# A change to a kernel

A Trainium2 kernel in raw Bass. Each change is traced through the code before it is run; then its result is given, and at the end why.

## The inputs

From the reference program:

~~~python
D_MODEL = 1024
BATCH = 1
SEQ = 1024
DEPTH = 1
DEC_BATCH = 8
DEC_SEQ = 16
PAST_LEN = 512
CHUNK = 64
RMS_EPS = 1e-6
L2_EPS = 1e-6
A_HEADS = 8
A_HEAD_DIM = 64
A_WIDTH = A_HEADS * A_HEAD_DIM
A_PREV_CHUNKS = 8
A_REACH = A_PREV_CHUNKS * CHUNK
A_BAND = A_REACH + CHUNK
MAX_REL = 128
B_HEADS = 4
B_DK = 128
B_DV = 128
B_KW = B_HEADS * B_DK
B_VW = B_HEADS * B_DV
B_CONV_CH = 2 * B_KW + B_VW
CONV_WIDTH = 4
D_FF = 4 * D_MODEL
IN_SPLIT_SIZES = (A_WIDTH, A_WIDTH, A_WIDTH, B_CONV_CH, B_VW, B_HEADS, B_HEADS, D_MODEL, D_MODEL)
IN_COLS = sum(IN_SPLIT_SIZES)
kernel_name = "hybrid_chunkband_attn_gated_deltanet_step"
_drawn_inputs = setup_inputs
def setup_inputs(seed: int = 0) -> dict:
    key = jax.random.key(seed)
    ks = jax.random.split(key, 24)
    f32 = jnp.float32
    cache_len = min(A_REACH, PAST_LEN)
    def nrm(k, shape, scale):
        return jax.random.normal(k, shape, f32) * scale
    def gain(k, shape):
        return 1.0 + 0.02 * jax.random.normal(k, shape, f32)
    return {
        'x_prompt': nrm(ks[0], (BATCH, SEQ, D_MODEL), 1.0),
        'x_sample': nrm(ks[1], (DEC_BATCH, DEC_SEQ, D_MODEL), 1.0),
        'cache_attn_k': nrm(ks[2], (DEPTH, DEC_BATCH, cache_len, A_HEADS, A_HEAD_DIM), 1.0),
        'cache_attn_v': nrm(ks[3], (DEPTH, DEC_BATCH, cache_len, A_HEADS, A_HEAD_DIM), 1.0),
        'state_conv': nrm(ks[4], (DEPTH, DEC_BATCH, CONV_WIDTH - 1, B_CONV_CH), 1.0),
        'state_delta': nrm(ks[5], (DEPTH, DEC_BATCH, B_HEADS, B_DK, B_DV), B_DK ** -0.5),
        'norm_mix_pre': gain(ks[6], (DEPTH, D_MODEL)),
        'w_in': nrm(ks[7], (DEPTH, D_MODEL, IN_COLS), D_MODEL ** -0.5),
        'rel_bias': nrm(ks[8], (DEPTH, A_HEADS, 2 * MAX_REL + 1), 0.2),
        'conv_w': nrm(ks[9], (DEPTH, CONV_WIDTH, B_CONV_CH), CONV_WIDTH ** -0.5),
        'a_log': jnp.log(jax.random.uniform(ks[10], (DEPTH, B_HEADS), f32, 1.0, 16.0)),
        'dt_bias': nrm(ks[11], (DEPTH, B_HEADS), 0.1),
        'delta_norm_w': gain(ks[12], (DEPTH, B_DV)),
        'w_proj_a': nrm(ks[13], (DEPTH, A_WIDTH, D_MODEL), A_WIDTH ** -0.5),
        'w_proj_b': nrm(ks[14], (DEPTH, B_VW, D_MODEL), B_VW ** -0.5),
        'w_out': nrm(ks[15], (DEPTH, D_MODEL, D_MODEL), D_MODEL ** -0.5),
        'norm_mix_post': gain(ks[16], (DEPTH, D_MODEL)),
        'norm_mlp_pre': gain(ks[17], (DEPTH, D_MODEL)),
        'w_up': nrm(ks[18], (DEPTH, D_MODEL, D_FF), D_MODEL ** -0.5),
        'w_down': nrm(ks[19], (DEPTH, D_FF, D_MODEL), D_FF ** -0.5),
        'norm_mlp_post': gain(ks[20], (DEPTH, D_MODEL)),
    }
def setup_inputs(seed=0):
    import zlib
    import numpy as np
    out = dict(_drawn_inputs(seed))
    spreads = {}
    factors = {'dt_bias': 3.915,
     'delta_norm_w': 37.28,
     'norm_mix_post': 10.265,
     'norm_mlp_pre': 37.399,
     'norm_mlp_post': 64.425,
     'rel_bias': 6.114,
     'cache_attn_k': 3.377}
    for name, (base, spread) in spreads.items():
        noise = np.random.default_rng([zlib.crc32(name.encode()), seed]).standard_normal(out[name].shape)
        drawn = base * np.exp(spread * noise) if base else spread * noise
        out[name] = __import__('jax').numpy.asarray(drawn.astype(out[name].dtype))
    for name, factor in factors.items():
        out[name] = (out[name] * factor).astype(out[name].dtype)
    return out
~~~

## The kernel

This version passes the check below. Parts that the changes do not touch are left out, as marked.

~~~python
import math
from contextlib import ExitStack
import concourse.bass as bass
from concourse import mybir
ALU = mybir.AluOpType
ACT = mybir.ActivationFunctionType
AX = mybir.AxisListType
F32 = mybir.dt.float32
F32R = mybir.dt.float32r
P = 128
D = 1024
DC = D // P
# ... lines 13 to 51 left out
def weight_pipe(env, tag, memory):
    w = Env()
    w.raw, w.hi, w.lo = memory
    w.landed = sems(env, tag, *[f"w_landed{i}" for i in range(WRING)])
# ... lines 56 to 60 left out
def load_slab(sp, w, i, s, src):
    sp.wait_ge(w.lo_made, 2 * i + s + 1)
    sp.dma_start(w.raw[s][:, :, :], src).then_inc(w.landed[s], 16)
def split_hi(act, w, i, s, last=None):
    act.wait_ge(w.landed[s], 16 * i + 16)
# ... lines 66 to 82 left out
def stage_norm_in(env):
    nc, I = env.nc, env.inp
# ... lines 85 to 90 left out
    with ExitStack() as c:
# ... lines 92 to 125 left out
        def split_low(eng, g):
            eng.wait_ge(hi_made, g + 1)
            eng.tensor_tensor(out_of(env.x_lo, g), h[:, g % HRING, :, :],
# ... lines 129 to 131 left out
        def _(sp):
# ... lines 133 to 137 left out
            for t in range(1, NT):
                sp.dma_start(x[:, t, :], xp[t] if t < NPT else xs).then_inc(xl[t], 16)
                if t in SLAB_AT:
                    n = SLAB_AT.index(t)
                    sp.dma_start(w.raw[n][:, :, :], w_in[:, :, n * P:(n + 1) * P]).then_inc(w.landed[n], 16)
# ... lines 143 to 155 left out
        def _(act):
            act.wait_ge(const, 1)
            for t in range(NT):
# ... lines 159 to 169 left out
                if t - 1 in SLAB_AT:
                    split_hi(act, w, 0, SLAB_AT.index(t - 1))
# ... lines 172 to 198 left out
        def _(pool):
# ... lines 200 to 216 left out
            for t in range(NT):
                split_low(pool, 2 * t)
                if t + 1 in SLAB_AT:
                    split_lo(pool, w, 0, SLAB_AT.index(t + 1))
# ... lines 221 to 258 left out
def stage_in_proj(env):
    nc, I = env.nc, env.inp
    with ExitStack() as c:
# ... lines 262 to 266 left out
        ORDER = ([(i, "out") for i in (0, 1, 2)] + [(6, "conv"), (3, "out"), (7, "conv"), (4, "out"), (8, "conv"), (5, "out")]
                 + [x for n in (9, 10, 11) for x in ((n, "conv"), (n + 5, "out"))]
                 + [(i, "z") for i in (12, 13)] + [(i, "out") for i in range(17, sum(NSLAB) // 2)])
        KIND = [kind for _, kind in ORDER]
        def count(i, *kinds):
            return sum(kind in kinds for kind in KIND[:i])
# ... lines 273 to 287 left out
        row_bank = c.enter_context(nc.psum_tensor("i_rows", [P, 512], F32))
        ab_row = staged("i_ab_row", [P, T])
        strips = staged("i_strips", [P, 2 * HB])
        at_, sp_m, sp_e = (staged(f"i_{name}", [P, 2 * NT, 2]) for name in ("at", "sp_m", "sp_e"))
        pab_bank = c.enter_context(nc.psum_tensor("i_pab", [P, 512], F32))
        pab = pab_bank[:, 0:4 * NT * HB].rearrange("p (n c) -> p n c", c=2 * HB)
        rows = (row_bank, pab_bank, row_bank)
        block = c.enter_context(nc.Block())
        NA, NZ = 3 * AW // P, COL_Z // P
        NS = sum(NSLAB)
        w_in = I["w_in"].rearrange("l (c p) n -> p (l c) n", p=P)
        HALF = NS // 2
        CREDIT = env.credit
        S0, S1 = 3, HALF - 1
        NM, NE = 9, 10
        SKIP = S1 - S0
        sprod, sev, usum, uhi_made, ulo_made, x_dve, x_act = sems(
            env, "i", "seven_products", "seven_read", "w_sums", "w_sums_hi", "w_sums_lo", "x_sums_dve", "x_sums_act")
        at = (nc.sbuf_base + 31) // 32 * 32
        def low(name, shape):
            nonlocal at
            t, plain_ = (nc.alloc_sbuf_tensor_at(name + tag, shape, dt, offset=at)[:, :, :] for tag, dt in (("", F32R), ("_sum", F32)))
            at += 4 * math.prod(shape[1:])
            return t, plain_
        G0, G1, G2 = (slice(g * TG, (g + 1) * TG) for g in range(NTG))
        H0, H1 = slice(0, DC // 2), slice(DC // 2, DC)
        x_part = {name: [x[:, h, g] for x in (env.x_hi, env.x_lo)]
                  for name, h, g in (("11", H0, G0), ("12", H0, G1), ("21", H1, G0), ("22", H1, G1))}
        T_, T_sum = {}, {}
        for k in (3, 1, 2):
            T_[k], T_sum[k] = zip(*[low(f"i_t{k}_{kind}", [P, DC // 2, TG]) for kind in ("hi", "lo")])
        T_[4] = x_part["12"]
        T_sum[4] = [nc.alloc_sbuf_tensor_at(f"i_t4_{kind}_sum", [P, DC, T], F32, offset=env.x_at + 4 * DC * T * n)[:, H0, G1]
                    for n, kind in enumerate(("hi", "lo"))]
        X = {1: x_part["11"], 2: x_part["21"], 3: x_part["22"], 4: T_[4], 5: T_[1], 6: T_[2], 7: T_[3]}
        TSUM = {3: (x_part["22"], x_part["12"], ALU.subtract), 1: (x_part["12"], x_part["11"], ALU.subtract),
                2: (T_[3], x_part["11"], ALU.add), 4: (T_[2], x_part["21"], ALU.subtract)}
        U, U_sum = {}, {}
        for k in (7, 5, 6, 3):
            (hi, _), (lo, U_sum[k]) = (low(f"i_u{k}_{kind}", [P, DC // 2, P]) for kind in ("hi", "lo"))
            U[k] = (hi, lo)
        w11, w12, w21, w22 = (w.raw[s_][:, h, :] for s_ in range(2) for h in (H0, H1))
        USUM = {7: (w11, w21, ALU.subtract), 5: (w21, w22, ALU.add), 6: (U_sum[5], w11, ALU.subtract),
                3: (w12, U_sum[6], ALU.subtract)}
        UORDER = (7, 5, 6, 3)
        PORDER = ("a", 1, 2, "b", 4, 6, 7, 5, 3)
        assert at <= nc.sbuf_usable_end
        at = env.arena + 2 * 4 * T
        R, R_sum = zip(*[low(f"i_again_{kind}", [P, DC // 2, TG]) for kind in ("hi", "lo")])
        RESTORE_AT = S1 - 3
        X_STEPS = ((1, 0, 0, ((3, 0),)), (1, 0, 1, ((3, 1),)), (1, 0, 2, ((3, 2),)), (1, 1, 0, ((1, 0),)),
                   (1, 1, 1, ((3, 3),)), (1, 1, 2, ((1, 1),)), (2, 0, 0, ((1, 2),)), (2, 0, 1, ((2, 0),)),
                   (2, 0, 2, ((1, 3),)), (2, 1, 0, ((2, 1), (2, 2))), (2, 1, 1, ((2, 3), (4, 0), (4, 1), (4, 2))),
                   (2, 1, 2, ((4, 3),)))
        x_order = [todo for *_, steps in X_STEPS for todo in steps]
        X_TOTAL = {k: x_order.index((k, 2)) + 1 for k in TSUM}
        X_READY = {k: x_order.index((t, 3)) + 1 if t else 1 for k, t in ((4, 4), (5, 1), (6, 2), (7, 3), (3, None))}
        bank = {"a": row_bank, 1: pab_bank, 2: ps[0], "b": ps[1], 4: ps[2], 6: ps[3], 7: ps[4], 5: ps[5], 3: ps[1]}
        def cols(i, s):
            n = 2 * ORDER[i][0] + s
            first = n * P if n < NSLAB[0] else COL_GATE + (n - NSLAB[0]) * P
            return slice(first, first + P)
        def rows_of(i, s):
            n = 2 * ORDER[i][0] + s
            return slice(n * P, n * P + P)
        def seven(i, p):
            return sprod, NM * (i - S0) + p
        def read(i, e):
            return sev, NE * (i - S0) + e
        @block.sync
        def _(sp):
            for i in range(1, HALF):
                if i > S0:
                    sp.wait_ge(usum, 4 * (min(i, S1) - S0))
                for s in range(2):
                    load_slab(sp, w, i, s, w_in[:, :, cols(i, s)])
            qkv_end = 1 + max(i for i in range(HALF) if ORDER[i][0] < NA // 2)
            for s in range(2):
                sp.wait_ge(sent[s], 16 * count(qkv_end, "out"))
            sp.wait_ge(*seven(S1 - 1, NM))
# ... lines 368 to 378 stand in the diff
            for i in range(1, HALF):
                split_lo(pool, w, i, 0)
                if i != S0:
                    split_lo(pool, w, i, 1)
                if not S0 <= i < S1:
# ... lines 384 to 395 stand in the diff
                    w_sum_lo(i, k)
        @block.scalar
        def _(act):
            def slab_hi(i, s):
                if i <= S0:
                    split_hi(act, w, i, s)
                elif i <= S1:
                    split_hi(act, w, i, s, seven(i - 1, 2 * s + 3))
                else:
                    split_hi(act, w, i, s, (prod, NTG * (2 * (i - SKIP) + s + 1)))
            def x_sum_hi(k):
                act.wait_ge(x_dve, X_TOTAL[k])
                act.activation(T_[k][0], T_sum[k][1], ACT.Copy).then_inc(x_act, 1)
            def w_sum_hi(i, k):
                act.wait_ge(usum, 4 * (i - S0) + UORDER.index(k) + 1)
                act.activation(U[k][0], U_sum[k], ACT.Copy).then_inc(uhi_made, 1)
            def whole(i, s):
                if S0 <= i < S1:
                    act.wait_ge(*read(i, 10 - 2 * s))
                else:
                    at = i if i < S0 else i - SKIP
                    act.wait_ge(free, 3 * (2 * at + s) + 3 + CREDIT)
            def store(i, s):
                whole(i, s)
                act.dma_start(env.proj[rows_of(i, s), :], st[s][:, :]).then_inc(sent[s], 16)
            def silu(i, s):
                n = 2 * count(i, "conv", "z") + s
                if KIND[i] == "conv":
                    act.wait_ge(conv_c, n + 1)
                else:
                    whole(i, s)
                act.activation(y[s][:, :], y[s][:, :], ACT.Silu).then_inc(silued, 1)
                act.wait_ge(silued, n + 1)
                act.dma_start(env.proj[rows_of(i, s), :], y[s][:, :]).then_inc(y_sent[s], 16)
            for s in range(2):
                split_hi(act, w, 1, s)
                store(0, s)
            act.wait_ge(tail, 2)
            act.activation(env.beta[:, :, :], env.ab[:, :, 1, :], ACT.Sigmoid).then_inc(gact, 1)
            act.activation(env.alog[:, :], env.alog[:, :], ACT.Exp).then_inc(gact, 1)
            act.wait_ge(gated, 3)
            act.activation(sp_e[:, :, :], sp_e[:, :, :], ACT.Exp, scale=-1.0).then_inc(gact, 1)
            act.wait_ge(gact, 3)
            act.activation(sp_e[:, :, :], sp_e[:, :, :], ACT.Ln, bias=1.0).then_inc(gact, 1)
            slab_hi(2, 0)
            store(1, 0)
            x_sum_hi(3)
            slab_hi(2, 1)
            store(1, 1)
            x_sum_hi(1)
            slab_hi(3, 0)
            store(2, 0)
            x_sum_hi(2)
            for k in UORDER:
                w_sum_hi(S0, k)
            slab_hi(3, 1)
            x_sum_hi(4)
            store(2, 1)
            for i in range(S0, S1):
                before = i > S0 and KIND[i - 1] != "out"
                slab_hi(i + 1, 0)
                if before:
                    silu(i - 1, 0)
                slab_hi(i + 1, 1)
                more = i + 1 < S1
                if more:
                    w_sum_hi(i + 1, 7)
                    w_sum_hi(i + 1, 5)
                if before:
                    silu(i - 1, 1)
                if KIND[i] == "out":
                    store(i, 1)
                if more:
                    w_sum_hi(i + 1, 6)
                if KIND[i] == "out":
                    store(i, 0)
                if more:
                    w_sum_hi(i + 1, 3)
                if i == RESTORE_AT + 1:
                    act.wait_ge(x_dve, len(x_order) + 3)
                    act.activation(R[0], R_sum[1], ACT.Copy).then_inc(x_act, 1)
            for i in range(S1, HALF):
                for s in range(2):
                    if i + 1 < HALF:
                        slab_hi(i + 1, s)
                    store(i, s)
            act.wait_ge(env.v_in, 16)
            act.wait_ge(env.qk_in, 32)
        @block.vector
        def _(dve):
            dve.sem_inc(free, CREDIT)
            for s in range(2):
                dve.memset(rp[s][:, 0:CW - 1], 0.0).then_inc(halo, 1)
            dve.tensor_reduce(strips[:, :], env.ident[:, :].rearrange("p (j c) -> p c j", j=4)[:, 0:2 * HB, :], AX.X, ALU.add
                              ).then_inc(ab_read, 1)
            def copied(i, s, g):
                at = i if i < S0 else i - SKIP
                if g == 0 and i:
                    dve.wait_ge(sent[s], 16 * count(i, "out"))
                dve.wait_ge(prod, 3 * (2 * at + s) + g + 1 + CREDIT)
                dve.tensor_copy(st[s][:, g * TG:(g + 1) * TG], ps[3 * s + g][:, 0:TG]).then_inc(free, 1)
            for s in range(2):
                for g in range(NTG):
                    copied(0, s, g)
            for g in range(NTG):
                dve.wait_ge(ab_rows, g + 1)
                dve.tensor_copy(ab_row[:, g * TG:(g + 1) * TG], rows[g][:, 0:TG]).then_inc(ab_read, 1)
            dve.wait_ge(ab_made, 1)
            for x in range(2):
                part = slice(64 * x, 64 * x + 64)
                src = pab[part, :, :].rearrange("i n (k q x) -> i x n k q", k=2, x=2)
                dve.tensor_copy(env.ab[part, :, :, :], src[:, x, :, :, :]).then_inc(tail, 1)
            dve.wait_ge(tail, 2)
            steps = 0
            def step(ins):
                nonlocal steps
                ins.then_inc(gated, 1)
                steps += 1
                dve.wait_ge(gated, steps)
            step(dve.tensor_tensor(at_[:, :, :], env.ab[:, :, 0, :], bc(env.dtb[:, :], 1, 2 * NT), ALU.add))
            step(dve.tensor_scalar(sp_m[:, :, :], at_[:, :, :], 0.0, None, ALU.max))
            step(dve.scalar_tensor_tensor(out=sp_e[:, :, :], in0=sp_m[:, :, :], scalar=2.0, in1=at_[:, :, :],
                                          op0=ALU.mult, op1=ALU.subtract))
            dve.wait_ge(gact, 4)
            step(dve.tensor_tensor(sp_m[:, :, :], sp_m[:, :, :], sp_e[:, :, :], ALU.add))
            step(dve.tensor_scalar(sp_m[:, :, :], sp_m[:, :, :], -1.0, None, ALU.mult))
            step(dve.tensor_tensor(env.g[:, :, :], sp_m[:, :, :], bc(env.alog[:, :], 1, 2 * NT), ALU.mult))
            sums = 0
            def sum_step(one, two, op, out, out_sum, n, made):
                nonlocal sums
                if n < 2:
                    dve.wait_ge(x_dve, sums) if sums else None
                    dve.tensor_tensor(out_sum[n], one[n].bitcast(F32), two[n].bitcast(F32), op).then_inc(x_dve, 1)
                elif n == 2:
                    dve.wait_ge(x_dve, sums)
                    dve.tensor_tensor(out_sum[1], out_sum[0], out_sum[1], ALU.add).then_inc(x_dve, 1)
                else:
                    dve.wait_ge(x_act, made)
                    dve.tensor_tensor(out[1], out_sum[1], out[0].bitcast(F32), ALU.subtract).then_inc(x_dve, 1)
                sums += 1
            for i, s, g, todo in X_STEPS:
                copied(i, s, g)
                for k, n in todo:
                    sum_step(*TSUM[k], T_[k], T_sum[k], n, tuple(TSUM).index(k) + 1)
            def restore(n):
                if n == 0:
                    dve.wait_ge(conv_c, 2 * count(HALF, "conv"))
                    dve.wait_ge(y_sent[0], env.proj_sent[2][1])
                sum_step(T_[1], x_part["11"], ALU.add, R, R_sum, n, len(TSUM) + 1)
            hist = CW - 1
            def part_of(i, s, g):
                if KIND[i] == "conv":
                    return rp[s][:, hist + g * TG:hist + (g + 1) * TG]
                return (st if KIND[i] == "out" else y)[s][:, g * TG:(g + 1) * TG]
            def y_free(i, s):
                k = count(i, "conv", "z")
                if k:
                    dve.wait_ge(y_sent[s], 16 * k)
            def last_group(i, s):
                dve.wait_ge(*seven(i, 3 * s + 1))
                src = bank["ab"[s]]
                if KIND[i] != "conv":
                    if KIND[i] == "out":
                        dve.wait_ge(sent[s], 16 * count(i, "out"))
                    else:
                        y_free(i, s)
                    dve.tensor_copy(part_of(i, s, 2), src[:, 0:TG]).then_inc(sev, 1)
                    return
                cc = 2 * count(i, "conv") + s
                rest = TP - 2 * TG
                if cc >= 2:
                    dve.wait_ge(conv_c, 2 * count(i, "conv"))
                dve.tensor_copy(rs[s][:, :, 0:hist], env.state_t[:, cc, :].rearrange("p (b w) -> p b w", w=hist)
                                ).then_inc(conv_in, 1)
                dve.tensor_copy(rp[s][:, hist + 2 * TG:hist + TP], src[:, 0:rest]).then_inc(conv_in, 1)
                dve.tensor_copy(rs[s][:, :, hist:], src[:, rest:TG].rearrange("p (b t) -> p b t", t=TS)
                                ).then_inc(sev, 1)
            def first_product(i):
                dve.wait_ge(*seven(i, 2))
                dve.tensor_copy(part_of(i, 0, 0), bank[1][:, 0:TG]).then_inc(sev, 1)
            def groups(i):
                def m(k):
                    return bank[k][:, 0:TG]
                c11, c12, c21, c22 = (part_of(i, s, g) for s in range(2) for g in range(2))
                dve.wait_ge(*seven(i, 6))
                dve.wait_ge(*read(i, 2))
                dve.tensor_tensor(c12, c11, m(6), ALU.add).then_inc(sev, 1)
                dve.wait_ge(*read(i, 4))
# ... lines 584 to 598 stand in the diff
                dve.wait_ge(conv_in, 2 * n + 2)
                dve.wait_ge(halo, 2)
                dve.tensor_copy(env.conv_tail[:, n, 0:hist], rp[s][:, TP:TP + hist]).then_inc(tail, 1)
                dve.tensor_copy(env.conv_tail[:, n, hist:].rearrange("p (b w) -> p b w", w=hist),
                                rs[s][:, :, TS:TS + hist]).then_inc(tail, 1)
                y_free(i, s)
                for j in range(CW):
                    for half in range(2):
                        if half == 0:
                            o, v = y[s][:, 0:TP], rp[s][:, j:j + TP]
                        else:
                            o = y[s][:, TP:].rearrange("p (b t) -> p b t", t=TS)
                            v = rs[s][:, :, j:j + TS]
                        wj = env.convw[:, j, n:n + 1]
                        if j == 0:
                            ins = dve.tensor_scalar(o, v, wj, None, ALU.mult)
                        else:
                            dve.wait_ge(conv_y, 6 * n + 2 * (j - 1) + half + 1)
                            ins = dve.scalar_tensor_tensor(out=o, in0=v, scalar=wj, in1=o,
                                                           op0=ALU.mult, op1=ALU.add)
                        if j < CW - 1:
                            ins.then_inc(conv_y, 1)
                        elif half == 1:
                            ins.then_inc(conv_c, 1)
            for i in range(S0, S1):
                before = i > S0 and KIND[i - 1] == "conv"
                if before:
                    convolved(i - 1, 0)
                last_group(i, 0)
                first_product(i)
                last_group(i, 1)
                if before:
                    convolved(i - 1, 1)
                groups(i)
                if i == RESTORE_AT:
                    for n in range(3):
                        restore(n)
                if i == RESTORE_AT + 1:
                    restore(3)
            for i in range(S1, HALF):
                for s in range(2):
                    for g in range(NTG):
                        copied(i, s, g)
        @block.tensor
        def _(pe):
            pe.wait_ge(ab_land, 16)
            for g in range(NTG):
                if g == 2:
                    pe.wait_ge(ab_read, 2)
                for k in range(2 * DC):
                    part = (env.x_lo, env.x_hi)[k // DC]
                    last = pe.matmul(rows[g][32 * (k % 4):32 * (k % 4) + 32, 0:TG], wab[:, k % DC, :],
                                     part[:, k % DC, g * TG:(g + 1) * TG].bitcast(F32), start=k < 4, stop=k >= 2 * DC - 4)
                last.then_inc(ab_rows, 1)
            pe.wait_ge(ab_read, NTG + 1)
            for n in range(2 * NT):
                first = TP + 64 * n if n < 2 else 64 * (n - 2)
                for x in range(2):
                    last = pe.matmul(pab[64 * x:64 * x + 64, n, :], ab_row[:, first:first + 64],
                                     strips[:, :], start=True, stop=True)
            last.then_inc(ab_made, 1)
            def plain(i, at):
                for s in range(2):
                    pe.wait_ge(w.lo_made, 2 * i + s + 1 + WRING)
                    for g in range(NTG):
                        pe.wait_ge(free, 3 * (2 * at + s) + g + 1)
                        tokens = slice(g * TG, (g + 1) * TG)
                        if i < S0 or g != 1:
                            last = slab_products(pe, w, s, env.x_hi, env.x_lo, ps[3 * s + g][:, 0:TG], range(DC), tokens)
                        else:
                            n = 0
                            for c in range(DC):
                                x_hi, x_lo = [R[x][:, c, :] if c < DC // 2 else (env.x_hi, env.x_lo)[x][:, c, tokens] for x in range(2)]
                                for a, b in ((w.lo, x_hi), (w.hi, x_lo), (w.hi, x_hi)):
                                    last = pe.matmul(ps[3 * s + g][:, 0:TG], a[s][:, c, :], b, start=n == 0, stop=n == 3 * DC - 1)
                                    n += 1
                        last.then_inc(prod, 1)
            def block(w_hi, w_lo, x, out):
                n = 0
                for c in range(DC // 2):
# ... lines 679 to 682 left out
            def bank_free(i, k):
# ... lines 684 to 687 left out
                elif i > S0:
                    if k in last:
                        pe.wait_ge(*read(i - 1, last[k]))
                elif k in first:
                    pe.wait_ge(free, CREDIT + 6 * (S0 - 1) + first[k])
            for i in range(1, S0):
                plain(i, i)
            pe.wait_ge(tail, 2)
            for i in range(S0, S1):
                for s, mine in ((0, ((1, H0), (2, H1))), (1, ((4, H1),))):
# ... lines 698 to 700 left out
                    for k, part in mine:
                        bank_free(i, k)
                        if k == 4 and i == S0:
                            pe.wait_ge(x_dve, X_READY[k])
                        block(w.hi[s][:, part, :], w.lo[s][:, part, :], X[k], bank[k])
                for k in (6, 7, 5, 3):
                    pe.wait_ge(ulo_made, 4 * (i - S0) + UORDER.index(k) + 1)
                    if i == S0 and k != 3:
# ... lines 709 to 711 left out
            pe.wait_ge(*read(S1 - 1, NE))
            pe.wait_ge(x_dve, len(x_order) + 4)
            for i in range(S1, HALF):
                plain(i, i - SKIP)
def stage_attention(env):
    nc, I, O_ = env.nc, env.inp, env.out
# ... lines 718 to 735 left out
    with ExitStack() as c:
# ... lines 737 to 766 left out
        S = c.enter_context(nc.psum_tensor("a_S", [P, 1536], F32))
# ... lines 768 to 794 left out
        def scale(eng, u):
            x = s[u % SR][:, 0:keys_of(u)[2] * P if prompt(u) else KEYS]
            return eng.tensor_scalar(x, x, rinv[:, u % SR:u % SR + 1], None, ALU.mult)
# ... lines 798 to 863 left out
        def _(pool):
# ... lines 865 to 875 left out
            for k, L in enumerate((64, TS)):
# ... lines 877 to 891 left out
            for k, s in enumerate(LEVELS):
# ... lines 893 to 914 left out
        def pre_read(eng, n, copy, sem):
            kind, t = PRE[n]
            eng.wait_ge(pre_made, n + 1)
# ... lines 918 to 1052 left out
        def _(pe):
            for n, (kind, t) in enumerate(PRE):
# ... lines 1055 to 1171 left out
def stage_delta(env):
    nc, I, O_ = env.nc, env.inp, env.out
    L = 64
# ... lines 1175 to 1186 left out
    def scan_places(g):
# ... lines 1188 to 1190 left out
        for i, n in enumerate(ns):
# ... lines 1192 to 1219 left out
    def schedule():
        out = [("grp", 0, "decay"), ("grp", 0, "sums"), ("grp", 0, "cols")]
        for g, mine in enumerate(GROUPS):
# ... lines 1223 to 1231 left out
    def has(eng, item):
        kind, n, s = item
        if kind == "grp":
            return {"decay": ("pool", "pe", "act"), "sums": ("pool" if n else "act", "pe", "dve"), "cols": ("pe", "act", "dve")}[s].count(eng)
        if kind == "prep":
            return {"pair": ("pe", "dve", "pool"), "turn": ("pe", "act", "dve", "pool"), "x0": ("pe", "dve"),
                    "x0t": ("pe", "act", "pool"), "solve": ("pe", "act")}.get(
                        s, ("pe", "act") if s.endswith("a") else ("pe", "dve")).count(eng)
        if kind == "scan":
            return {"read": ("pe", "dve", "act", "pool"), "write": ("pe", "dve"), "out": ("pe", "dve", "act")}[s].count(eng)
        if kind == "heads":
            return {"mask": ("pool",), "read": ("pe", "dve", "act", "pool"), "out": ("pe", "dve", "act"),
                    "spread": ("dve",), "write": ("pe", "dve")}[s].count(eng)
        return {"mean": ("dve", "act"), "norm": ("dve",)}.get(s, ("pe", "dve")).count(eng)
    place = {}
    for eng in ("pe", "act", "dve", "pool"):
        for kind in ("grp", "prep", "scan", "heads", "fin"):
            for i, item in enumerate(x for x in SCHED if x[0] == kind and has(eng, x)
                                     and not (eng in ("act", "pool") and x[2] in ("sums", "out"))):
                place[(eng, *item)] = i + 1
    sem = {}
    for eng, what in (("pe", "products"), ("act", "moved"), ("dve", "combined"), ("pool", "masked")):
        for kind in ("grp", "prep", "scan", "heads", "fin"):
            sem[eng, kind], = sems(env, "d", f"{kind}_{what}")
    def wait(e, eng, *item):
        e.wait_ge(sem[eng, item[0]], place[(eng, *item)])
    def did(eng, ins, item):
        ins.then_inc(sem[eng, item[0]], 1)
    shared = [x for x in SCHED if x[0] == "grp" or (x[0] == "fin" and x[2].startswith("turn"))]
    readers = {"decay": ("act",), "sums": ("dve",), "cols": ("act", "dve")}
    def shared_free(pe, item):
        i = shared.index(item)
        if i:
            for eng in readers.get(shared[i - 1][2], ("dve",)):
                wait(pe, eng, *shared[i - 1])
# ... lines 1267 to 1272 left out
    with ExitStack() as c:
# ... lines 1274 to 1280 left out
        sq = [at(f"sq{i}", [P, HB, 4 * L], a) for i, a in enumerate((top + 2 * 4096, env.level_at))]
# ... lines 1282 to 1290 left out
        S0 = [sb(f"s0{i}", [P, 2, L]) for i in range(4)]
# ... lines 1292 to 1296 left out
        S, Sd = sb("state", [P, 2, 2, P]), sb("state_decayed", [P, 2, 2, P])
# ... lines 1298 to 1340 left out
        def _(sp):
# ... lines 1342 to 1355 left out
            for g in range(2, NG):
# ... lines 1357 to 1359 left out
                if g == 2:
                    for k, h in enumerate((0, 2, 1, 3)):
# ... lines 1362 to 1364 left out
                    for raw, sem_, m in ((env.raw[0], ahead0, 0), (env.raw[1], ahead1, 1)):
                        for k, name in enumerate(("w_proj_a", "w_proj_b")):
# ... lines 1367 to 1380 left out
        def _(pool):
            for item in SCHED:
# ... lines 1383 to 1429 left out
                elif s == "turn":
# ... lines 1431 to 1434 left out
                    ins = pool.tensor_tensor(S0[k][:, :, :], bc(env.identc[:, :], 1, 2), bc(s_[:, n, :], 2, L), ALU.mult)
# ... lines 1436 to 1556 left out
        def _(dve):
# ... lines 1558 to 1572 left out
            for item in SCHED:
# ... lines 1574 to 1593 left out
                elif kind == "prep":
# ... lines 1595 to 1614 left out
                    elif s == "x0":
# ... lines 1616 to 1619 left out
                        for p in range(2):
                            ins = dve.scalar_tensor_tensor(out=DD[k][:, 0, p, :], in0=B[k][:, p * L:p * L + L],
                                                           scalar=negs[:, n, p:p + 1], in1=S0[k][:, p, :],
# ... lines 1623 to 1704 left out
        def _(pe):
            pe.wait_ge(gates, 3)
            for i, m in enumerate((env.cum, env.after)):
# ... lines 1708 to 1712 left out
            for item in SCHED:
# ... lines 1714 to 1739 left out
                elif kind == "prep":
# ... lines 1741 to 1760 left out
                    elif s == "x0":
                        wait(pe, "dve", "prep", n, "turn")
                        wait(pe, "pool", "prep", n, "turn")
                        for x, p in XP:
                            ins = pe.matmul(b[half(x), p * L:p * L + L], M[k][half(x), 0, p, :], S0[k][half(x), p, :],
# ... lines 1766 to 1872 left out
def stage_tail(env):
    nc, I, O_ = env.nc, env.inp, env.out
# ... lines 1875 to 1883 left out
    slab = {key: n for n, key in enumerate(SLABS)}
    landing = {}
    total = [0, 0]
    for n, key in enumerate(SLABS):
# ... lines 1888 to 1892 left out
    up_no = {key: e for e, key in enumerate(ups)}
# ... lines 1894 to 1912 left out
    with ExitStack() as c:
# ... lines 1914 to 1927 left out
        w1 = [[at(f"w1_{kind}{i}", [P, 2, 512], F32R, offset=HI + (2 * i + k) * SLAB) for i in range(4)]
              for k, kind in enumerate(("hi", "lo"))]
        gain1 = at("gain1", [P, D], offset=HI + 4 * DC * T - SLAB)
        f_hi, f_lo = ([[at(f"f_{kind}{par}{a}", [P, T], F32R, offset=HI + 4 * T * (4 * par + 2 * k + a))
                        for a in range(2)] for par in range(2)] for k, kind in enumerate(("hi", "lo")))
# ... lines 1933 to 1942 left out
        w0 = [[at(f"w0_{kind}{i}", [P, 2, 512], F32R, offset=W0 + (2 * i + k) * SLAB) for i in range(3)]
              for k, kind in enumerate(("hi", "lo"))]
        wm = [[at(f"wm_{kind}{i}", [P, DC, P], F32R, offset=W0 + (2 * i + k) * SLAB) for i in range(3)]
              for k, kind in enumerate(("hi", "lo"))]
# ... lines 1947 to 1983 left out
        def _(sp):
# ... lines 1985 to 1987 left out
            def load(n):
# ... lines 1989 to 1992 left out
                if key[0] == "m":
                    for k, name in enumerate(("w_proj_a", "w_proj_b")):
# ... lines 1995 to 2120 left out
        def _(act):
# ... lines 2122 to 2258 left out
            for half, total in enumerate((ss0, ss1)):
# ... lines 2260 to 2266 left out
        def _(dve):
# ... lines 2268 to 2280 left out
            for i, (m, g) in enumerate(MSTEP):
# ... lines 2282 to 2374 left out
        def _(pe):
            for i, (m, g) in enumerate(MSTEP):
# ... lines 2377 to 2498 left out
def build(nc, inp, out):
    with ExitStack() as ctx:
# ... lines 2501 to 2516 left out
        env.hi0, env.lo0 = (nc.alloc_sbuf_tensor_at(f"t_{kind}0", [P, DC, P], F32R, offset=top + (2 + i) * SLAB)
                            for i, kind in enumerate(("hi", "lo")))
# ... lines 2519 to 2580 left out
~~~

## The check

Each version is built for the chip and then run in the instruction-level simulator with its race detector on. The run must end, and the outputs must be finite and agree with the reference within bounds. A version can fail by a data race, a semaphore race, a deadlock, NaN or inf, wrong values, a read of memory that it has not written, or a refusal by the build. The simulator fills memory that was never written with NaN and refuses most reads of bytes that still belong to an earlier tile.

## Change 1, to the kernel above

~~~diff
--- before.py
+++ after.py
@@ -368,11 +368,13 @@
             for dst, row, sem in ((env.v, 2 * AW, env.v_in), (env.k, AW, env.qk_in), (env.q, 0, env.qk_in)):
                 sp.dma_start(dst[:, :, :], env.proj[row:row + AW, :].rearrange("(c p) t -> p c t", p=P)
                              ).then_inc(sem, 16)
+        def w_sum(eng, i, k):
+            one, two, op = USUM[k]
+            if k in (6, 3):
+                eng.wait_ge(usum, 4 * (i - S0) + UORDER.index(k))
+            eng.tensor_tensor(U_sum[k], one, two, op).then_inc(usum, 1)
         @block.gpsimd
         def _(pool):
-            def w_sum(k):
-                one, two, op = USUM[k]
-                pool.tensor_tensor(U_sum[k], one, two, op).then_inc(usum, 1)
             def w_sum_lo(i, k):
                 pool.wait_ge(uhi_made, 4 * (i - S0) + UORDER.index(k) + 1)
                 pool.tensor_tensor(U[k][1], U_sum[k], U[k][0].bitcast(F32), ALU.subtract).then_inc(ulo_made, 1)
@@ -384,12 +386,8 @@
                     continue
                 if i == S0:
                     pool.wait_ge(w.landed[1], 16 * i + 16)
-                for e, k in enumerate(UORDER):
-                    if i > S0:
-                        pool.wait_ge(*seven(i - 1, PORDER.index(k) + 1))
-                    if k in (6, 3):
-                        pool.wait_ge(usum, 4 * (i - S0) + e)
-                    w_sum(k)
+                    for k in UORDER:
+                        w_sum(pool, i, k)
                 if i == S0:
                     split_lo(pool, w, i, 1)
                 for k in UORDER:
@@ -584,15 +582,25 @@
                 dve.tensor_tensor(c11, c11, m(2), ALU.add).then_inc(sev, 1)
                 dve.wait_ge(*seven(i, 7))
                 dve.tensor_tensor(c21, c12, m(7), ALU.add).then_inc(sev, 1)
+                if i + 1 < S1:
+                    for x in range(2):
+                        dve.wait_ge(w.landed[x], 16 * (i + 1) + 16)
+                    dve.wait_ge(ulo_made, 4 * (i - S0) + 4)
+                    w_sum(dve, i + 1, 7)
                 dve.wait_ge(*seven(i, 8))
                 dve.wait_ge(*read(i, 6))
                 dve.tensor_tensor(c22, c21, m(5), ALU.add).then_inc(sev, 1)
                 dve.wait_ge(*read(i, 7))
                 dve.tensor_tensor(c21, c21, m(4), ALU.subtract).then_inc(sev, 1)
                 dve.tensor_tensor(c12, c12, m(5), ALU.add).then_inc(sev, 1)
+                if i + 1 < S1:
+                    w_sum(dve, i + 1, 5)
+                    w_sum(dve, i + 1, 6)
                 dve.wait_ge(*seven(i, 9))
                 dve.wait_ge(*read(i, 9))
                 dve.tensor_tensor(c12, c12, m(3), ALU.add).then_inc(sev, 1)
+                if i + 1 < S1:
+                    w_sum(dve, i + 1, 3)
             def convolved(i, s):
                 n = 2 * count(i, "conv") + s
                 dve.wait_ge(*read(i, NE))
~~~

### Trace

1. Hunks in order.
 - SP/Pool hunk: `w_sum` leaves the Pool body and takes an engine `eng`. It reads `w.raw[0..1]`, `U_sum[5]` and `U_sum[6]`, writes `U_sum[k]`, and waits on and increments `usum`.
 - Pool loop hunk: the four sums now run only under `if i == S0`. The `seven(i - 1, PORDER.index(k) + 1)` waits go. The `w_sum_lo` loop stays.
 - DVE `groups` hunk: for `i + 1 < S1`, waits on `w.landed[0]`, `w.landed[1]` and `ulo_made`, then sum 7. Sums 5 and 6 come after the `c12` add of m(5), and sum 3 after the `c12` add of m(3).

2. Names and aliases. `(hi, _), (lo, U_sum[k]) = (low(...) ...)` makes `U_sum[k]` the fp32 tensor at the same offset as the F32R tensor `U[k][1]`. So `w_sum_lo`, which does `pool.tensor_tensor(U[k][1], U_sum[k], U[k][0].bitcast(F32), ALU.subtract)`, replaces the sum by its low part in place. Size: [128, 4, 128] fp32, 2048 bytes per partition. Nothing new is allocated, so there is no space question. Operands are SBUF fp32, legal on DVE.

3. Do the removed product waits have replacements? PORDER gives product 7 position 7, product 5 position 8, product 6 position 6 and product 3 position 9. On DVE, sum 7 for i+1 follows `dve.wait_ge(*seven(i, 7))`. Sums 5 and 6 follow `seven(i, 8)`, and sum 3 follows `seven(i, 9)`. Each old `U[k][1]` has been read by PE before it is overwritten. Closed.

4. Are the previous slab's ACT read and Pool write of `U_sum[k]` finished? DVE waits for `ulo_made` at 4(i-3)+4, so for i = 3 at 4. Each Pool low step waits on `uhi_made`, hence on ACT's read. Old contents are settled for all four k. Closed.

5. Are the raw slabs right? For i = 3, DVE waits for `w.landed[x]` at 80, and slab 4's load makes the count 16*4+16 = 80. SP's next load (i = 5) waits for `usum` at 4*(5-3) = 8, the full set for slab 4, before overwriting raw. Closed by `sp.wait_ge(usum, 4 * (min(i, S1) - S0))`.

6. Is `usum` met by mixed increments? Pool gives 1 to 4 for slab 3. DVE's first increment (5) follows `ulo_made` 4, which needs `uhi_made` 4, which needs `usum` 4. From then on DVE alone increments. ACT's wait for (i=4, k=7) is 5, for k=5 it is 6, for k=6 it is 7 and for k=3 it is 8. No count can be met by a wrong increment. Closed.

7. Can the waits form a cycle? At i = 3, DVE needs slab 4 landed. SP needs `usum` 4 and the low split of slab 3, both obtained from Pool and ACT without DVE's later work. ACT's slab-3 high steps precede its loop. At i = 4, `ulo_made` 8 needs ACT's `w_sum_hi(4, 3)`, the last of iteration 3, whose stores need `read(3, 8)` and `read(3, 10)`. DVE makes those in iteration 3, and sum 3 for slab 4 is also issued there. At the last trip, i = S1-1, no sum is made, and ACT's `more` agrees. No cycle is seen.

8. The chained sums. `USUM` has 6: (U_sum[5], w11, subtract) and 3: (w12, U_sum[6], subtract). Sum 6 must read `U_sum[5]`, and sum 3 must read `U_sum[6]`, while they still hold sums. Previously Pool issued all four sums before any `w_sum_lo`, on the same engine. What orders them now? Slab 4 (DVE i = 3):
 - DVE sum 5: `usum` 6. DVE then waits for `usum` 6 and starts sum 6, reading `U_sum[5]`.
 - ACT: `w_sum_hi(4, 5)` waits for `usum` 6 only, then raises `uhi_made` to 6.
 - Pool: `w_sum_lo(4, 5)` waits for `uhi_made` at 4*1+1+1 = 6, then writes `U[5][1]`, the same bytes.
 Pool's path starts from sum 5's completion, and nothing in it waits for sum 6 (`usum` 7). DVE's read of `U_sum[5]` and Pool's write are unordered.

9. Does the pair 6/3 fare better? DVE sum 6 makes `usum` 7. DVE then waits for `seven(3, 9)` and `read(3, 9)`, does an add, and only then runs sum 3, reading `U_sum[6]`.
 ACT, for i = 3 with KIND "conv" (ORDER[3] is (6, "conv")), has `before` False and no stores. It goes straight to `w_sum_hi(4, 6)`, which waits for `usum` 7 and makes `uhi_made` 7.
 Pool's `w_sum_lo(4, 6)` waits for `uhi_made` 4+2+1 = 7 and overwrites `U[6][1]`.
 None of these waits names `usum` 8 or product 9. DVE sits behind PE's last product of slab 3 while Pool is free to write, so the window is wide. If Pool goes first, sum 3 subtracts a residual instead of the sum, and `U[3]` is wrong.

10. Could an earlier Pool wait hold it back? Before the low steps of i = 4, Pool runs `split_lo(pool, w, 4, 0)` and `split_lo(pool, w, 4, 1)`. Their body is left out. They depend on ACT's high splits, whose printed waits are `seven(3, 3)` and `seven(3, 5)`, both earlier than product 9. They also precede `w_sum_lo(4, 7)` in Pool's queue, and a wait there on `usum` 8 is not shown. ACT's `w_sum_hi(4, 3)` does wait for `usum` 8, but it comes after the step for 6, and only Pool's last low step waits on it. Nothing closes the question.

11. Same pattern for later slabs: for an "out" slab, ACT places `store(i, 1)` with `read(i, 8)` before the step for 6. Sum 3 comes after read 9, so that does not order it either. The fault repeats on every trip from i = 3 to S1-2.

12. Weighing. Semaphore counts, product reuse, raw slab reuse and progress all close. What breaks is the in-place low part against the chained sum: DVE reads of `U_sum[5]` and `U_sum[6]` against Pool writes of `U[5][1]` and `U[6][1]`, with no happens-before either way. The missing order holds on every schedule, while wrong values are only its consequence when Pool wins. With the race detector on, a data race on SBUF should be reported first, around slab 4's sums.

Verdict before the run: it fails with a data race (chance of passing: 4 in 100).

### Result

The version failed with a data race.

~~~text
RaceCondition: Single-core race (core 0)
WRITE(i_u5_lo_652) without proper synchronization with prior op READ(i_u5_lo_sum_653) which is DVE instruction #111, but this WRITE is only synchronized with DVE instructions through #110.
Prior Instruction I-1553 : DVE TensorTensor wait:S[i_w_sums]>=6 out=[dt.float32@i_u6_lo_sum_657_set:[[512, 128], [1, 512]]] in=[dt.float32@i_u5_lo_sum_653_set:[[512, 128], [1, 512]], dt.float32@i_w_raw0_set:[[1024, 128], [1, 512]]] op=AluOpType.subtract  update:S[i_w_sums]++1
Current Instruction I-812 :  PL TensorTensor wait:S[i_w_sums_hi]>=6 out=[dt.float32r@i_u5_lo_652_set:[[512, 128], [1, 512]]] in=[dt.float32@i_u5_lo_sum_653_set:[[512, 128], [1, 512]], dt.float32@i_u5_hi_650_set:[[512, 128], [1, 512]]] op=AluOpType.subtract  update:S[i_w_sums_lo]++1
~~~

## Trying a fix

Step 8 found this fault: I-1553, DVE #111, is slab 4's sum 6 reading `U_sum[5]` after `usum` 6; I-812 is Pool's `w_sum_lo(4, 5)` with `uhi_made` 6. Step 9's pair needs the same: Pool must wait for the chained reader's `usum` before writing.

~~~diff
--- before.py
+++ after.py
@@ -377,4 +377,6 @@
         def _(pool):
             def w_sum_lo(i, k):
+                if k in (5, 6):
+                    pool.wait_ge(usum, 4 * (i - S0) + UORDER.index(k) + 2)
                 pool.wait_ge(uhi_made, 4 * (i - S0) + UORDER.index(k) + 1)
                 pool.tensor_tensor(U[k][1], U_sum[k], U[k][0].bitcast(F32), ALU.subtract).then_inc(ulo_made, 1)
~~~

For slab 4 the new waits are `usum` 7 before the low step of 5 and 8 before that of 6, so sums 6 and 3 have completed their reads. Sum 3 needs slab 3's product 9 and earlier DVE reads, which do not depend on slab 4's low parts, so no cycle appears. Later `usum` increments follow the counted ones. The left-out split helpers and an unseen second fault are the remaining risk. Chance of passing: 90 in 100.

The patched version deadlocked.

~~~text
DeadlockException: Deadlock detected!
simulate(): machine quiescent with 34 timeline(s) still parked — deadlock:
  core 0 I-1369: parked on SemWait { wait: SyncWait { sync_type: semaphore, id: 151, ant_name: Some("i_w_sums"), wait_mode: sem_ge_imm, wait_value: Some(57), wait_reg: None }, receive_overhead_ns: 8 }
  core 0 I-1371: parked on DeviceAcquire { device: Engine { engine: Activation, component: WAIT_STAGE }, role: OTHER, parts: DeviceParts { mask: 65535, mode: 0 } }
  core 0 I-1373: parked on DeviceAcquire { device: Engine { engine: Activation, component: WAIT_STAGE }, role: OTHER, parts: DeviceParts { mask: 65535, mode: 0 } }
  core 0 I-1375: parked on DeviceAcquire { device: Engine { engine: Activation, component: WAIT_STAGE }, role: OTHER, parts: DeviceParts { mask: 65535, mode: 0 } }
[cut]
~~~

### A second try, on top of the first

The first try's race is gone; a deadlock that change 1 also brought, missed by step 7, now shows. I-1369 waits for `i_w_sums` 57 = 4*(17-3)+1: ACT's `w_sum_hi(17, 7)` in trip 16. DVE makes that sum in `groups(16)`, after `last_group(16, 1)`. Slab 16 is "z", so that copy calls `y_free(16, 1)`, waiting for `y_sent[1]` 16*7 = 112 (six conv slabs and slab 15). The seventh store is `silu(15, 1)`, which ACT places after `w_sum_hi(17, 7)` and `w_sum_hi(17, 5)`. Pool's old sums needed no DVE copy; moving `w_sum` into `groups` closed the cycle. ACT must issue `silu(i - 1, 1)` before either high step, which keeps the DVE sums.

~~~diff
--- before.py
+++ after.py
@@ -458,10 +458,10 @@
                     silu(i - 1, 0)
                 slab_hi(i + 1, 1)
+                if before:
+                    silu(i - 1, 1)
                 more = i + 1 < S1
                 if more:
                     w_sum_hi(i + 1, 7)
                     w_sum_hi(i + 1, 5)
-                if before:
-                    silu(i - 1, 1)
                 if KIND[i] == "out":
                     store(i, 1)
~~~

At trip 16 `silu(15, 1)` needs only `read(15, 8)`, already made, so its store frees `y[1]` and DVE reaches `groups(16)`. For a conv slab it needs `convolved(i - 1, 1)`, which DVE issues before `groups(i)` and which waits for no high step of slab i+1. The order among silu calls stays. Remaining risk is a later cycle near the restore, or a race in left-out lines. Chance of passing: 88 in 100.

The patched version passed the check.

The run confirms both repairs together in the simulator; the patched version was not run on a chip, and the move was not tested alone. The patch cures both faults. Conv slabs did not need the move, and it adds no wait on later DVE work there: DVE issues `convolved(i - 1, 1)` before `groups(i)`, which makes the sums that those high steps wait for. "Pool's old sums needed no DVE copy" is too wide: sum 3 waited for product 9, whose bank `ps[1]` DVE's copy of "b" likely frees.

## Why change 1 failed

Deciding rule, from code and message: a completion of a sum does not order a later reader of that sum. Before the change, the Pool queue held every chained reader ahead of every in-place write. A chip would be exposed too: the Trainium skill's architecture page says engines run in parallel and synchronize only through semaphores. If Pool writes first, the chained sum takes the low residual.

The second fault has its own rule: work moved into an in-order queue inherits every wait ahead of it. Sum 7 left a queue in which it waited for product 7 and joined one in which `y_free` stands in front, while ACT held the store that `y_free` needs behind the high step of that very sum.

The trace in hindsight. The forecast of a data race was right. Step 8 decided it and names the reported pair. Step 9's second pair, `U_sum[6]` read by sum 3 against the write of `U[6][1]`, was not reported; the patched version orders it with `usum` 8.

Step 7 is false where it says "No cycle is seen": it follows only trips 3 and 4 and glances at the last one, and the second run stopped on a cycle at i = 16, a "z" slab that follows another "z" slab. Step 12 is false for the same reason where it says that progress closes. Step 7 is also wrong to give ACT's iteration 3 stores: `KIND[3]` is "conv", so it has none, as step 9 says.

Step 10 rested partly on the left-out body of `split_lo`; the first message settles that nothing there orders the pair.

To carry over. When a chain of sums moves off the engine that later overwrites them in place, check that each overwrite is ordered after the last sum that reads the buffer, not only after the sum that filled it. Then trace the waits ahead of the sums in their new queue through every kind of slab, not only the first trips.
